# A change to a kernel

A Trainium2 kernel in raw Bass. Each change is traced through the code before it is run; then its result is given, and at the end why.

## The inputs

From the reference program:

~~~python
D_MODEL = 1024
BATCH = 1
SEQ = 128
DEPTH = 2
DEC_BATCH = 1
DEC_SEQ = 512
PAST_LEN = 128
GRID_W = 64
N_HEADS = 16
N_KV_HEADS = 4
HEAD_DIM = D_MODEL // N_HEADS
Q_W = N_HEADS * HEAD_DIM
KV_W = N_KV_HEADS * HEAD_DIM
AXIS_DIM = HEAD_DIM // 2
ROPE_THETA = 10000.0
Q_BLOCK = 128
D_CONV = D_MODEL // 2
CONV_K = 31
N_EXPERTS = 16
N_GROUPS = 4
EXPERTS_PER_GROUP = N_EXPERTS // N_GROUPS
TOP_K = 2
D_EXPERT = D_MODEL // 4
IN_W = Q_W + 2 * KV_W + 2 * D_CONV + 2 * D_MODEL
EPS = 1e-6
kernel_name = "hybrid_prefix_diffusion_gqa_conformer_moe_step"
_drawn_inputs = setup_inputs
def setup_inputs(seed: int = 0) -> dict:
    key = jax.random.key(seed)
    ks = jax.random.split(key, 32)
    f32 = jnp.float32
    def nrm(k, shape, scale):
        return jax.random.normal(k, shape, f32) * scale
    D = D_MODEL
    return {
        'x_prompt': nrm(ks[0], (BATCH, SEQ, D), 1.0),
        'x_sample': nrm(ks[1], (DEC_BATCH, DEC_SEQ, D), 1.0),
        'cache_k': nrm(ks[2], (DEC_BATCH, DEPTH, PAST_LEN, N_KV_HEADS, HEAD_DIM), 1.0),
        'cache_v': nrm(ks[3], (DEC_BATCH, DEPTH, PAST_LEN, N_KV_HEADS, HEAD_DIM), 1.0),
        'c': nrm(ks[4], (DEC_BATCH, D), 1.0),
        'c_ctx': nrm(ks[5], (D,), 1.0),
        'norm1_g': 1.0 + nrm(ks[6], (DEPTH, D), 0.02),
        'w_ada': nrm(ks[7], (DEPTH, D, 6 * D), 0.5 * D ** -0.5),
        'b_ada': nrm(ks[8], (DEPTH, 6 * D), 0.02),
        'w_in': nrm(ks[9], (DEPTH, D, IN_W), D ** -0.5),
        'q_norm_g': 1.0 + nrm(ks[10], (DEPTH, HEAD_DIM), 0.02),
        'k_norm_g': 1.0 + nrm(ks[11], (DEPTH, HEAD_DIM), 0.02),
        'w_attn_o': nrm(ks[12], (DEPTH, Q_W, D), Q_W ** -0.5),
        'conv_w': nrm(ks[13], (DEPTH, CONV_K, D_CONV), CONV_K ** -0.5),
        'conv_b': nrm(ks[14], (DEPTH, D_CONV), 0.02),
        'conv_ln_g': 1.0 + nrm(ks[15], (DEPTH, D_CONV), 0.02),
        'conv_ln_b': nrm(ks[16], (DEPTH, D_CONV), 0.02),
        'w_conv_o': nrm(ks[17], (DEPTH, D_CONV, D), D_CONV ** -0.5),
        'w_out': nrm(ks[18], (DEPTH, D, D), D ** -0.5),
        'norm2_g': 1.0 + nrm(ks[19], (DEPTH, D), 0.02),
        'w_router': nrm(ks[20], (D, N_EXPERTS), D ** -0.5),
        'router_bias': nrm(ks[21], (N_EXPERTS,), 0.01),
        'w_gate': nrm(ks[22], (DEPTH, N_EXPERTS, D, D_EXPERT), D ** -0.5),
        'w_up': nrm(ks[23], (DEPTH, N_EXPERTS, D, D_EXPERT), D ** -0.5),
        'w_down': nrm(ks[24], (DEPTH, N_EXPERTS, D_EXPERT, D), D_EXPERT ** -0.5),
        'final_norm_g': 1.0 + nrm(ks[25], (D,), 0.02),
    }
def setup_inputs(seed=0):
    import zlib
    import numpy as np
    out = dict(_drawn_inputs(seed))
    spreads = {}
    factors = {'cache_k': 3.371,
     'cache_v': 2.797,
     'q_norm_g': 3.439,
     'conv_ln_g': 3.364,
     'conv_ln_b': 6.157,
     'final_norm_g': 2.795}
    for name, (base, spread) in spreads.items():
        noise = np.random.default_rng([zlib.crc32(name.encode()), seed]).standard_normal(out[name].shape)
        drawn = base * np.exp(spread * noise) if base else spread * noise
        out[name] = __import__('jax').numpy.asarray(drawn.astype(out[name].dtype))
    for name, factor in factors.items():
        out[name] = (out[name] * factor).astype(out[name].dtype)
    return out
~~~

## The kernel

This version passes the check below. Parts that the changes do not touch are left out, as marked.

~~~python
from contextlib import ExitStack
import numpy as np
import concourse.bass as bass
from concourse import mybir
F32, F32R = mybir.dt.float32, mybir.dt.float32r
U32, I32 = mybir.dt.uint32, mybir.dt.int32
ALU, ACT, AX = mybir.AluOpType, mybir.ActivationFunctionType, mybir.AxisListType
P = 128
D = 1024
DEPTH = 2
KC = D // P
LT, NT = 4, 5
# ... lines 13 to 21 left out
UNIT = 2048
CW = PAD + NLAT + PAD + PAD + P + PAD
CO = CW - 2 * PAD
CTX0 = NLAT + 2 * PAD
MAXT = (2 * NTOK) // P + NE + 1
SKIP = 1 << 20
# ... lines 28 to 43 stand in the diff
        self.section = "before"
        self.count = {"before": {}, "layer": {}, "after": {}}
        self.events = {}
        self.alias = {}
        self.banks = {}
    def raised(self, sem, event, by):
        n = self.count[self.section].get(sem, 0) + by
        self.count[self.section][sem] = n
        if event is not None:
            assert event not in self.events or self.section == "before", event
            self.events[event] = (sem, self.section, n)
    def order_drains(self):
# ... lines 56 to 64 stand in the diff
        before = self.known.count["before"].get(sem, 0)
        per = self.known.count["layer"].get(sem, 0)
        if section == "before":
            return sem, n
        if section == "after":
            return sem, before + DEPTH * per + n
        if l is None:
            return sem, before + (DEPTH - 1) * per + n
        n += before - (per if previous else 0)
        assert n > 0, event
        return sem, l * per + n
class Counts:
    def __init__(self, ledger, sems):
        self.led, self.sems, self.l, self.steps = ledger, sems, None, 0
    def at(self, *event, previous=False):
        if self.led.known is None:
            return self.sems("uncounted"), 1
        sem, value = self.led.value(event, self.l, previous)
        return self.sems(sem), value
    def up(self, sem, *event, by=1):
        self.led.raised(sem, event or None, by)
        return self.sems(sem), by
    def step(self):
        self.steps += 1
        return self.up("v_step", "v", self.steps)
    def bank(self, name):
        return self.led.banks.get(name, 0) if self.led.known is None else self.led.known.banks[name]
    def filled(self, name):
        return self.up(f"psum_full{self.bank(name)}", "filled", name)
    def drained(self, name):
        return self.up(f"psum_drained{self.bank(name)}", "drained", name)
# ... lines 96 to 99 left out
def _build(nc, io, out, ledger, ctx):
    semd = {}
    def sems(name):
        if name not in semd:
            semd[name] = ctx.enter_context(nc.semaphore(name))
        return semd[name]
    base = (nc.sbuf_base + 63) // 64 * 64
    KB = 1024
    R_RAW = base
    R_W = R_RAW + 16 * KB
    R_Q = R_W + 32 * KB
    R_U = R_Q + 20 * KB
    R_A = R_U + 40 * KB
# ... lines 113 to 115 left out
    def at(name, shape, dt, offset):
        return nc.alloc_sbuf_tensor_at(name, shape, dt, offset=offset)
    def const(name, shape, dt=F32):
        n = int(np.prod(shape[1:])) * 4
        t = at(name, shape, dt, top[0])
        top[0] += (n + 31) // 32 * 32
        assert top[0] <= nc.sbuf_usable_end, name
        return t
    raw = at("raw", [P, 2, UNIT], F32, R_RAW)
    raw_x = [at(f"raw_x{i}", [P, UNIT], F32, R_A + (68 + 8 * i) * KB) for i in range(2)]
    w_hi = at("w_hi", [P, 2, UNIT], F32R, R_W)
    w_lo = at("w_lo", [P, 2, UNIT], F32R, R_W + 16 * KB)
# ... lines 128 to 192 left out
        return t
# ... lines 194 to 200 stand in the diff
    rq = at("rq", [P, 2, LT, DH], F32, R_A + 69 * KB)
# ... lines 202 to 204 left out
    mcol = const("mcol", [P, 2, 2, KC])
    n1col = const("n1col", [P, KC])
# ... lines 207 to 217 left out
    cmax = const("cmax", [P, GQ])
# ... lines 219 to 226 stand in the diff
    rb = const("rb", [P, NE])
# ... lines 228 to 249 left out
    rows = routed("rows", [P, 2, NT, 4], U32)
# ... lines 251 to 253 left out
    wrow = routed("wrow", [P, 1], F32)
# ... lines 255 to 261 stand in the diff
    mod_d = dram("mod_d", (2, 6 * D))
    h_d = dram("h_d", (NTOK, D))
    ha_d = dram("ha_d", (NTOK, D))
# ... lines 265 to 271 left out
        def take(self, name, bank=None):
# ... lines 273 to 276 left out
    fills = Banks()
    MM3 = ((0, 0), (0, 1), (1, 0))
# ... lines 279 to 292 stand in the diff
    @block.tensor
    def _(eng):
        T = Counts(ledger, sems)
        last = {}
        def fill(name, bank=None):
            b = fills.take(name, bank)
            if b in last:
# ... lines 300 to 334 stand in the diff
                    b = fill(("uT", c, part))
                    for i, t in enumerate(tiles):
                        ins = nc.tensor.transpose(ps[:, b, i * P:(i + 1) * P], xn[:, t, c * P:(c + 1) * P], ident[:, :])
# ... lines 338 to 340 left out
            for nu in range(3):
                bs = [fill(("qkv", nu, t)) for t in range(NT)]
                for kh in range(2):
                    n = U_QKV + 2 * nu + kh
                    eng.wait_ge(*T.at("w_lo", n))
# ... lines 346 to 439 left out
            for h in range(NH):
# ... lines 441 to 443 left out
                p_transposes(h, 0)
# ... lines 445 to 465 stand in the diff
                ctx_scores(h + 1)
# ... lines 467 to 475 stand in the diff
                    b = fill(("cvT", t))
                    c0 = t * P if t < LT else CTX0
# ... lines 478 to 480 left out
            for b8 in range(KC):
                if b8 == KC - 1:
                    conv_tokens()
                eng.wait_ge(*T.at("w_lo", gate_units(b8)[0]))
# ... lines 485 to 506 left out
            for nh in range(2):
                bs = [fill(("wo", nh, t)) for t in range(NT)]
                for kh in range(2):
                    n = U_OUT + 2 * nh + kh
                    eng.wait_ge(*T.at("w_lo", n))
                    s = (n) % 2
                    for t in range(NT):
                        for c in range(4):
                            k = kh * 4 + c
                            for w, x in MM3:
                                ins = mm(ps[:, bs[t], :], (m_hi, m_lo)[x][:, k, t * P:(t + 1) * P],
                                         (w_hi, w_lo)[w][:, s, c * 512:(c + 1) * 512],
                                         start=(k == 0 and w + x == 0), stop=(k == 7 and w == 1))
                        if kh == 1:
# ... lines 521 to 528 stand in the diff
                    b = fill(("u2T", t, i), (2 * t + i) % 6)
# ... lines 530 to 534 left out
            for t in range(NT + 1):
                if t < NT:
                    u2_transposes(t)
                if t >= 1:
# ... lines 539 to 543 left out
                    for k in range(KC):
                        ins = mm(ps[:, rbank, (t - 1) * NE:t * NE], u2_t[:, (t - 1) % 2, k, :], wr[:, k, :],
                                 start=(k == 0), stop=(k == KC - 1))
                    if t == NT:
# ... lines 548 to 560 stand in the diff
            eng.sem_inc(sems("passed_T"), 1)
            g0 = eng.value_load(start_i[0:1, NE + 1:NE + 2], min_val=1, max_val=DEPTH * MAXT)
# ... lines 563 to 569 left out
            for e in range(NE):
                eng.wait_ge(*T.at("w_lo", U_MOE + 3 * e + 1))
                eng.sem_inc(sems("passed_T"), 1)
# ... lines 573 to 575 left out
                with eng.Fori(lo, hi) as j:
# ... lines 577 to 590 left out
                    eng.wait_ge(*T.at("w_lo", U_MOE + 3 * e + 2))
# ... lines 592 to 599 left out
    def used(n):
# ... lines 601 to 607 stand in the diff
            return ("filled", (("gtc", "ao")[i % 2], i // 2, 1))
        if n < U_OUT:
            return ("filled", ("co", 2 * (n - U_CO) + 1, 1))
# ... lines 611 to 619 stand in the diff
            return KC * P
        if U_CO <= n < U_OUT:
            return CCH * 256
        return UNIT
    A_hs = h_d.rearrange("(t p) d -> p t d", p=P)
# ... lines 625 to 640 stand in the diff
                    eng.wait_ge(*S.at("drained", ("ao", KC - 1, 1)))
                else:
                    eng.wait_ge(*S.at(*raw_free(n - 4)))
                for i, (dst, src) in enumerate(pieces):
# ... lines 645 to 656 stand in the diff
                    load(n, (r(n, 4), io["w_in"][l, kh * 512:(kh + 1) * 512, nu * 512:(nu + 1) * 512].rearrange("(c p) n -> p c n", p=P)))
            for j in range(CCH):
                n = U_GLU + j
# ... lines 660 to 667 stand in the diff
                           io["w_in"][l, :, c0 + b8 * P:c0 + (b8 + 1) * P].rearrange("(c p) n -> p c n", p=P))
                          for i, c0 in enumerate((GATE0, GATE0 + D))))
# ... lines 670 to 678 left out
            def load_gate_up(e):
                for kh in range(2):
                    n = U_MOE + 3 * e + kh
                    load(n, *((r(n, 4)[:, :, i * DE:(i + 1) * DE],
# ... lines 683 to 690 stand in the diff
                n = U_MOE + 3 * e + 2
                load(n, (r(n, 2), io["w_down"][l, e, :, :].rearrange("(c p) n -> p c n", p=P)))
# ... lines 693 to 699 left out
    def _(eng):
        A = Counts(ledger, sems)
        act = nc.scalar.activation
# ... lines 703 to 718 stand in the diff
                eng.wait_ge(*A.at("w_raw", n))
                act(expert_half(n, 1), raw_of(n), ACT.Copy).then_inc(*A.up("a_hi", "w_hi", n))
            for t in range(NT):
                eng.wait_ge(*A.at("h", t, previous=True))
# ... lines 723 to 725 left out
            eng.wait_ge(*A.at("ss1", NT - 1))
# ... lines 727 to 733 stand in the diff
                    b = A.bank(("uT", c, part))
                    act(u_hi[:, c, c0:c0 + n], ps[:, b, 0:n], ACT.Identity,
                              bias=mcol[:, part, 0, c:c + 1], scale=mcol[:, part, 1, c:c + 1]).then_inc(*A.up("a_u", "u_hi", c, part))
            eng.wait_ge(*A.at("h_stored", NT - 1, previous=True))
            for nu in range(3):
                if nu == 2:
                    eng.wait_ge(*A.at("q_hss"))
                    act(hrs[:, :, 0:NH], hss[:, :, 0:NH], ACT.Sqrt, bias=eps[:, :], scale=1.0 / DH).then_inc(*A.up("a_ss", "q_hstd"))
# ... lines 742 to 780 left out
            def exps(h, t):
# ... lines 782 to 789 left out
                ins = act(probs[:, h % 2, t, :].rearrange("p (a b) -> p a b", a=2), ps[:, b0:b0 + 2, 0:HALF], ACT.Exp,
                          bias=nmax[:, h % 2, t:t + 1], accum_out=rsum[:, h % 2, t:t + 1])
# ... lines 792 to 877 left out
            for c in range(CCH):
                if c >= 2:
                    eng.wait_ge(*A.at("c_lo", c - 2))
                for part, (c0, n) in enumerate(((0, NLAT), (NLAT, P))):
                    eng.wait_ge(*A.at("filled", ("cT", c, part)))
                    b = A.bank(("cT", c, part))
                    act(c_f[:, c % 2, c0:c0 + n], ps[:, b, 0:n], ACT.Silu, bias=lnb[:, c:c + 1], scale=lng[:, c:c + 1]).then_inc(*A.drained(("cT", c, part)))
                eng.wait_ge(*A.at("drained", ("cT", c, 1)))
                act(c_hi[:, c, :], c_f[:, c % 2, :], ACT.Copy).then_inc(*A.up("a_c", "c_hi", c))
            for j in range(N_CO):
                hi(U_CO + j + 2)
                for b8 in (2 * j, 2 * j + 1):
                    eng.wait_ge(*A.at("merged", b8))
# ... lines 891 to 896 stand in the diff
            for i in range(2):
                eng.dma_start(a2_row[:, i, :], mod_d[i:i + 1, SC2:SC2 + D].broadcast_to([P, D])).then_inc(*A.up("rows_in", by=16))
                eng.dma_start(b2_row[:, i, :], mod_d[i:i + 1, SH2:SH2 + D].broadcast_to([P, D])).then_inc(*A.up("rows_in", by=16))
            eng.dma_start(n2_row[:, :], io["norm2_g"][bass.ds(l, 1), :].broadcast_to([P, D])).then_inc(*A.up("rows_in", "n2_in", by=16))
# ... lines 901 to 943 left out
            for e in range(NE):
# ... lines 945 to 952 stand in the diff
                    if e >= 1:
                        eng.wait_ge(sems("gu_full"), n0 + lo + 1)
                        eng.wait_ge(*A.at("w_lo", U_MOE + 3 * (e - 1) + 2))
# ... lines 956 to 960 left out
                else:
                    eng.wait_ge(*A.at("w_lo", U_MOE + 3 * (e - 1) + 2))
# ... lines 963 to 976 left out
            for t in range(NT):
                eng.dma_start(y_in[:, t, :, :], y_d.rearrange("(x t p) d -> t p x d", p=P, x=2)[t]).then_inc(*A.up(f"y_in{t}", "y_in", t, by=16))
    @block.vector
    def _(eng):
        V = Counts(ledger, sems)
        v = nc.vector
        ledger.section = "before"
        v.memset(tbase[:, 0:1], 1.0).then_inc(*V.up("v_pre"))
        v.memset(tbase[:, 1:2], 0.0).then_inc(*V.up("v_pre", "tbase"))
# ... lines 986 to 991 stand in the diff
            def lo(n):
                eng.wait_ge(*V.at("w_hi", n))
                ins = v.tensor_tensor(expert_half(n, 0), raw_of(n), expert_half(n, 1).bitcast(F32), ALU.subtract)
                ins.then_inc(*V.up("v_lo", "w_lo", n))
            eng.wait_ge(*V.at("std1"))
            v.reciprocal(rstd[:, 0:NT], std[:, 0:NT]).then_inc(*V.step())
            eng.wait_ge(*V.at("v", V.steps))
# ... lines 999 to 1024 stand in the diff
                    eng.wait_ge(*V.at("filled", ("uT", c, part)))
# ... lines 1026 to 1028 left out
                    v.tensor_scalar(u_tmp[:, c % 2, c0:c0 + n], ps[:, b, 0:n], mcol[:, part, 1, c:c + 1],
                                               mcol[:, part, 0, c:c + 1], ALU.mult, ALU.add).then_inc(*V.drained(("uT", c, part)))
# ... lines 1031 to 1193 left out
            def output(h):
# ... lines 1195 to 1198 left out
                v.tensor_tensor(o_t[x * DH:(x + 1) * DH, 0:LT, h // 2, :],
                                ps[0:DH, b, :].rearrange("p (t n) -> p t n", t=LT), osb[:, :].rearrange("p (t n) -> p t n", t=LT), ALU.add).then_inc(*V.drained(("O", h)))
# ... lines 1201 to 1206 left out
            for h in range(NH):
                if h + 1 < NH and (h + 1) % 2 == 0:
# ... lines 1209 to 1216 stand in the diff
                probs_lo(h, 2)
                maxima(h + 1, 1)
# ... lines 1219 to 1225 left out
                ctx_normalise(h + 1)
# ... lines 1227 to 1232 stand in the diff
                                      o_hi[:, k, :].rearrange("p (t n) -> p t n", t=NT).bitcast(F32), ALU.subtract).then_inc(*V.up("v_oh", *(("o_split",) if k == KC - 1 else ())))
# ... lines 1234 to 1260 left out
            for b8 in range(KC):
                for k, c in taps[b8 * share:(b8 + 1) * share]:
                    src = glu[:, c, k:k + CO]
# ... lines 1264 to 1422 left out
            src = 1
            for d in (1, 2, 4, 8):
# ... lines 1425 to 1428 left out
                src = dst
# ... lines 1430 to 1444 left out
            for x in range(2):
                v.tensor_copy(rows[:, x, :, 0], tokid[:, :]).then_inc(*V.step())
                v.tensor_scalar(rows[:, x, :, 1], tokid[:, :], float(x * NTOK), None, ALU.add).then_inc(*V.step())
                v.tensor_copy(rows[:, x, :, 2].bitcast(F32), wsel[:, x, :]).then_inc(*V.step())
                v.memset(rows[:, x, :, 3], 0).then_inc(*V.step())
                k = V.steps
            v.tensor_tensor(tbase[:, 1:2], start[:, NE:NE + 1], start[:, NE + 2:NE + 3], ALU.add).then_inc(*V.step())
            v.scalar_tensor_tensor(out=tbase[:, 0:1], in0=start[:, NE:NE + 1], scalar=1.0, in1=start[:, NE + 1:NE + 2], op0=ALU.add, op1=ALU.add).then_inc(*V.step())
# ... lines 1453 to 1460 stand in the diff
            n0 = eng.value_load(start_i[0:1, NE + 2:NE + 3], min_val=0, max_val=DEPTH * MAXT)
# ... lines 1462 to 1496 left out
        V.l = None
        ledger.section = "after"
# ... lines 1499 to 1507 left out
        A = Counts(ledger, sems)
        ledger.section = "after"
# ... lines 1510 to 1517 left out
    def _(eng):
        G = Counts(ledger, sems)
        g_ = nc.gpsimd
        ledger.section = "before"
        def dma(dst, src, sem, *event):
            eng.dma_start(dst, src).then_inc(*G.up(sem, *event, by=16))
        dma(craw[:, :, :], io["c_cols"], "g_in", "c_loaded")
        dma(h_cur[:, :, :], io["x_all"].rearrange("(t p) d -> p t d", p=P), "x_in", "x_in")
        dma(wr[:, :, :], io["w_router"].rearrange("(c p) e -> p c e", p=P), "g_in2")
# ... lines 1527 to 1532 stand in the diff
        g_.memset(tri[:, :], 1.0).then_inc(*G.up("g_c", "tri0"))
        g_.memset(ye[:, :], 0.0).then_inc(*G.up("g_c"))
        eng.wait_ge(*G.at("tri0"))
        eng.sem_inc(sems("passed_G"), 1)
        g_.affine_select(out=tri[:, :], in_=tri[:, :], compare_op=ALU.is_ge, fill=0.0, base=-1, pattern=[[1, P]], channel_multiplier=-1).then_inc(*G.up("g_c", "tri"))
        g_.affine_select(out=ident[:, :], in_=ident[:, :], compare_op=ALU.not_equal, fill=1.0, base=0, pattern=[[-1, P]], channel_multiplier=1).then_inc(*G.up("g_c", "ident_g"))
        g_.iota(iot[:, :], pattern=[[1, NE]], base=0, channel_multiplier=0, allow_small_or_imprecise_dtypes=True).then_inc(*G.up("g_c"))
        g_.iota(grpof[:, :], pattern=[[1, NG], [0, EPG]], base=0, channel_multiplier=0, allow_small_or_imprecise_dtypes=True).then_inc(*G.up("g_c"))
        g_.iota(tokid[:, :], pattern=[[P, NT]], base=0, channel_multiplier=1, allow_small_or_imprecise_dtypes=True).then_inc(*G.up("g_c"))
        g_.memset(blank[:, :, :], 0).then_inc(*G.up("g_c", "blank0"))
        eng.wait_ge(*G.at("blank0"))
        eng.sem_inc(sems("passed_G"), 1)
# ... lines 1545 to 1551 stand in the diff
            eng.dma_start(tab_d.rearrange("(p g) f -> p g f", p=P)[:, g, :], blank[:, g, :]).then_inc(sems("y_sent"), 16)
# ... lines 1553 to 1583 stand in the diff
                k = size(n)
                g_.tensor_tensor(w_lo[:, n % 2, 0:k], raw[:, n % 2, 0:k], w_hi[:, n % 2, 0:k].bitcast(F32), ALU.subtract).then_inc(*G.up("g_lo", "w_lo", n))
# ... lines 1586 to 1594 left out
            eng.sem_inc(sems("passed_G"), 1)
            eng.wait_ge(*G.at("std1"))
            eng.sem_inc(sems("passed_G"), 1)
            dma(kr[:, 0, :], io["cache_k"][0, l].rearrange("s h d -> s (h d)"), "cache")
            dma(vr[:, 0, :], io["cache_v"][0, l].rearrange("s h d -> s (h d)"), "cache", "cache_loaded")
# ... lines 1600 to 1613 stand in the diff
            dma(out["new_v"][0, l].rearrange("s h d -> s (h d)"), vr[:, 5, :], "out_kv", "kv_out")
# ... lines 1615 to 1632 stand in the diff
            eng.sem_inc(sems("passed_G"), 1)
            eng.wait_ge(*G.at("blanked"))
            eng.sem_inc(sems("passed_G"), 1)
            for x in range(2):
                for t in range(NT):
                    eng.indirect_dma_start(out=tab_d, out_offset=bass.IndirectOffsetOnAxis(ap=slot_u[:, x, t:t + 1], axis=0),
                                                 in_=rows[:, x, t, :], in_offset=None, bounds_check=MAXT * P - 1, oob_is_err=False).then_inc(*G.up("tab_st", "tab_row", x, t, by=16))
            eng.wait_ge(*G.at("tab_row", 1, NT - 1))
            eng.sem_inc(sems("passed_G"), 1)
# ... lines 1642 to 1644 left out
            eng.sem_inc(sems("passed_G"), 1)
            eng.wait_ge(*G.at("u2_out"))
# ... lines 1647 to 1654 stand in the diff
                eng.wait_ge(sems(sem), value)
                eng.sem_inc(sems("passed_G"), 1)
            def gather(j):
                at_j = tab[:, bass.ds(j, 1), 0] if not isinstance(j, int) else tab[:, j:j + 1, 0]
                g_.tensor_copy(gidx[:, :], at_j).then_inc(sems("g_idx"), 1)
# ... lines 1660 to 1682 left out
                eng.sem_inc(sems("passed_G"), 1)
                dma(h_d[t * P:(t + 1) * P, :], h_cur[:, t, :], "h_st", "h_stored", t)
        ledger.section = "after"
        G.l = None
# ... lines 1687 to 1689 left out
            eng.sem_inc(sems("passed_G"), 1)
# ... lines 1691 to 1695 left out
        eng.sem_inc(sems("passed_G"), 1)
        eng.wait_ge(*G.at("y_out", NT - 1))
        eng.sem_inc(sems("passed_G"), 1)
        eng.wait_ge(*G.at("kv_out"))
        eng.sem_inc(sems("passed_G"), 1)
# ... lines 1701 to 1711 left out
def kernel(**inputs):
# ... lines 1713 to 1729 left out
    def program(ledger):
        nc = bacc.Bacc("TRN2", target_bir_lowering=False, num_devices=1)
        io = {k: nc.dram_tensor(f"in_{k}", x.shape, mybir.dt.from_np(x.dtype), kind="ExternalInput").ap() for k, x in arrays.items()}
# ... lines 1733 to 1741 left out
~~~

## The check

Each version is built for the chip and then run in the instruction-level simulator with its race detector on. The run must end, and the outputs must be finite and agree with the reference within bounds. A version can fail by a data race, a semaphore race, a deadlock, NaN or inf, wrong values, a read of memory that it has not written, or a refusal by the build. The simulator fills memory that was never written with NaN and refuses most reads of bytes that still belong to an earlier tile. The race detector takes semaphore waits and drains, with what follows from them, as order. Queue order serves between TensorE's matmuls and transposes, except in the row-tile case below; on another engine it does not order a compute instruction's write after an earlier compute instruction's read, whatever the distance. It also counts as data races, when nothing orders them, two engines on one PSUM bank and 32-partition quadrant, reads included; two matmuls from different row tiles of one tiling mode into one bank and quadrant; and two Pool instructions in which different Q7 cores both read or both write the same 16 partitions, the cores being counted from each operand's start partition. A wait on an engine's compute instruction covers its earlier compute instructions. Most reads of SBUF or PSUM bytes last written under another tensor's name are refused, padding included.

## Change 1, to the kernel above

~~~diff
--- before.py
+++ after.py
@@ -28,16 +28,20 @@
 Q0, K0, GA0, GB0 = 0, QW, QW + 2 * KVW, QW + 2 * KVW + DC
 GATE0 = QW + 2 * KVW + 2 * DC
 SH1, SC1, G1, SH2, SC2, G2 = (i * D for i in range(6))
-N_ADA1, N_QKV, N_GLU, N_ADA2, N_GATE, N_CO, N_OUT, N_ADA3 = 8, 6, 4, 12, 16, 4, 4, 4
-U_QKV = N_ADA1
+N_QKV, N_GLU, N_ADA, N_GATE, N_CO, N_OUT = 6, 4, 24, 16, 4, 4
+U_QKV = 0
 U_GLU = U_QKV + N_QKV
-U_ADA2 = U_GLU + N_GLU
-U_GATE = U_ADA2 + N_ADA2
+U_ADA = U_GLU + N_GLU
+U_GATE = U_ADA + N_ADA
 U_CO = U_GATE + N_GATE
 U_OUT = U_CO + N_CO
-U_ADA3 = U_OUT + N_OUT
-U_MOE = U_ADA3 + N_ADA3
+U_MOE = U_OUT + N_OUT
 N_UNITS = U_MOE + 3 * NE
+MODW = 4 * 512
+NJ = MODW // 512
+MOD_ORDER = (1, 2, 0)
+ADA_OF_HEAD = ([0, 1], [2], [3, 4], [5], [6, 7], [8], [9, 10], [11], [12, 13], [14, 15],
+               [16, 17], [18], [19, 20], [21], [22, 23], [])
 class Ledger:
     def __init__(self, known=None):
         self.known = known
@@ -56,9 +60,9 @@
         n = {}
         for name, b in self.banks.items():
             if ("drained", name) in self.events:
-                n[b] = n.get(b, 0) + 1
                 sem, section, _ = self.events["drained", name]
-                self.events["drained", name] = (sem, section, n[b])
+                n[section, b] = n.get((section, b), 0) + 1
+                self.events["drained", name] = (sem, section, n[section, b])
     def value(self, event, l, previous):
         event = self.known.alias.get(event, event)
         sem, section, n = self.known.events[event]
@@ -194,7 +198,7 @@
     ident = const("ident", [P, P])
     ones = const("ones", [P, P])
     tri = const("tri", [P, P])
-    cs = const("cs", [P, 2, KC])
+    cs = const("cs", [P, KC, 32])
     craw = const("craw", [P, 2, KC])
     cosr = const("cosr", [P, LT, DH])
     sinr = const("sinr", [P, LT, DH])
@@ -219,8 +223,8 @@
     csum = const("csum", [P, GQ])
     bst = const("bst", [P, NT, 6])
     bag = const("bag", [P, NT, 2])
-    adab = at("adab", [2, 2, 512], F32, R_W + 24 * KB)
-    mrow = at("mrow", [2, 2, 512], F32, R_W + 28 * KB)
+    adab = at("adab", [P, 2, 512], F32, R_W + 24 * KB)
+    mrow = at("mrow", [P, 2, 512], F32, R_W + 28 * KB)
     osb = const("osb", [DH, NLAT])
     oscb = const("oscb", [DH, P])
     wr = const("wr", [P, KC, NE])
@@ -255,7 +259,6 @@
     ctxp = const("ctxp", [P, 2, P])
     cpt_hi = const("cpt_hi", [P, 2, P], F32R)
     cpt_lo = const("cpt_lo", [P, 2, P], F32R)
-    mrt = const("mrt", [32, P])
     ps = ctx.enter_context(nc.psum_tensor("ps", [P, 8, 512], F32))
     def dram(name, shape, dt=F32):
         return nc.dram_tensor(name, shape, dt, kind="Internal").ap()
@@ -279,14 +282,13 @@
     def ALIAS(event, of):
         ledger.alias[event] = of
     def slot_of(n):
-        return (n + 2) % 4 if n < U_QKV else n % 2 if n < U_MOE else (n - U_MOE + 2) % 4
+        return n % 2 if n < U_MOE else (n - U_MOE + 2) % 4
+    def raw_slot(s):
+        return raw[:, s, :] if s < 2 else raw_x[s - 2][:, :]
     def raw_of(n):
-        s = slot_of(n)
-        return raw[:, s, :] if s < 2 else raw_x[s - 2][:, :]
-    def ada_unit(u):
-        if u < N_ADA1:
-            return u
-        return U_ADA2 + u - N_ADA1 if u < N_ADA1 + N_ADA2 else U_ADA3 + u - N_ADA1 - N_ADA2
+        return raw_slot(slot_of(n))
+    def mod_slot(g):
+        return 0 if g == "first" else MOD_ORDER.index(g) % 2
     def gate_units(b):
         return U_GATE + 2 * b, U_GATE + 2 * b + 1
     block = ctx.enter_context(nc.Block())
@@ -300,35 +302,36 @@
                 eng.wait_ge(*T.at("drained", last[b]))
             last[b] = name
             return b
+        mm = nc.tensor.matmul
+        def ada(g, k, src, ready):
+            b = fill(("ada", g), 7) if k == 0 else fills.of["ada", g]
+            eng.wait_ge(*ready)
+            for j in range(NJ):
+                ins = mm(ps[32 * j:32 * j + 32, b, :], cs[:, k, :], src[:, j * 512:(j + 1) * 512], start=(k == 0), stop=(k == KC - 1))
+            if k < KC - 1:
+                ins.then_inc(*T.up("ada_used", "ada_used", g, k))
+            else:
+                ins.then_inc(*T.filled(("ada", g)))
+        def mod_columns(g):
+            b = fill(("mT", g))
+            eng.wait_ge(*T.at("drained", ("ada", g)))
+            for m in range(4):
+                ins = nc.tensor.transpose(ps[:, b, m * P:(m + 1) * P], mrow[:, mod_slot(g), m * P:(m + 1) * P], ident[:, :])
+            ins.then_inc(*T.filled(("mT", g)))
         ledger.section = "before"
         eng.wait_ge(*T.at("ident"))
         eng.wait_ge(*T.at("cs"))
+        for k in range(KC):
+            ada("first", k, raw_slot(k % 4), T.at("w_first", k))
+        mod_columns("first")
         for name in ("y_full", "gu_full"):
             eng.sem_inc(sems(name), 1)
         ledger.section = "layer"
-        mm = nc.tensor.matmul
         with eng.Fori(0, DEPTH) as l:
             T.l = l
-            def ada(u, rows, bank=None):
-                j, kh = divmod(u, 2)
-                b = fill(("ada", j), bank) if kh == 0 and rows[0] == 0 else fills.of["ada", j]
-                if rows[0] == 0:
-                    eng.wait_ge(*T.at("w_raw", ada_unit(u)))
-                for c in rows:
-                    k = kh * 4 + c
-                    ins = mm(ps[0:2, b, :], cs[:, :, k], raw_of(ada_unit(u))[:, c * 512:(c + 1) * 512], start=(k == 0), stop=(k == 7))
-                if rows[-1] == 3:
-                    if kh == 0:
-                        ins.then_inc(*T.up("ada_used", "ada_used", u))
-                    else:
-                        ins.then_inc(*T.filled(("ada", j)))
-            for u in range(N_ADA1):
-                ada(u, range(4))
-            b = fill(("mcol",))
-            eng.wait_ge(*T.at("mrt"))
-            eng.sem_inc(sems("passed_T"), 1)
-            ins = nc.tensor.transpose(ps[:, b, 0:32], mrt[:, :], ident[0:32, 0:32])
-            ins.then_inc(*T.filled(("mcol",)))
+            def ada_of(u):
+                g, k = divmod(u, KC)
+                ada(MOD_ORDER[g], k, raw_of(U_ADA + u), T.at("w_raw", U_ADA + u))
             eng.wait_ge(*T.at("xn"))
             for c in range(KC):
                 for part, tiles in ((0, range(LT)), (1, (LT,))):
@@ -445,21 +448,18 @@
                 p_transposes(h, 1)
                 if h:
                     ctx_values(h - 1)
-                u = N_ADA1 + h
-                modulating = u < N_ADA1 + N_ADA2
-                if modulating:
-                    ada(u, (0,), 7)
+                units = ADA_OF_HEAD[h]
+                if len(units) > 0:
+                    ada_of(units[0])
                 scores(h + 1, 0)
                 p_transposes(h, 2)
                 values(h, 0)
                 scores(h + 1, 1)
-                if modulating:
-                    ada(u, (1,))
                 p_transposes(h, 3)
                 values(h, 1)
                 scores(h + 1, 2)
-                if modulating:
-                    ada(u, (2,))
+                if len(units) > 1:
+                    ada_of(units[1])
                 p_transposes(h, 4)
                 values(h, 2)
                 scores(h + 1, 3)
@@ -467,9 +467,8 @@
                 ctx_transpose(h)
                 values(h, 3)
                 values(h, 4)
-                if modulating:
-                    ada(u, (3,))
             ctx_values(NH - 1)
+            mod_columns(0)
             def conv_tokens():
                 eng.wait_ge(*T.at("cv"))
                 for t in range(NT):
@@ -521,8 +520,6 @@
                             ins.then_inc(*T.filled(("wo", nh, t)))
                     if kh == 0:
                         ins.then_inc(*T.up("w_used", "w_used", n))
-            for u in range(N_ADA1 + N_ADA2, N_ADA1 + N_ADA2 + 2):
-                ada(u, range(4), 7)
             def u2_transposes(t):
                 eng.wait_ge(*T.at("u2", t))
                 for i in range(2):
@@ -548,13 +545,11 @@
                         ins.then_inc(*T.filled(("router",)))
                     else:
                         ins.then_inc(*T.up("u2t_used", "u2t_used", t - 1))
-            ada(N_ADA1 + N_ADA2 + 2, range(4), 0)
             eng.wait_ge(*T.at("mask"))
             b = fill(("place",))
             mm(ps[:, b, 0:NT * NE], tri[:, :], cnt[:, :, :].rearrange("p t e -> p (t e)"), start=True, stop=True)
             ins = mm(ps[:, b, 256:256 + NT * NE], ones[:, :], cnt[:, :, :].rearrange("p t e -> p (t e)"), start=True, stop=True)
             ins.then_inc(*T.filled(("place",)))
-            ada(N_ADA1 + N_ADA2 + 3, range(4), 0)
             for b in range(8):
                 eng.wait_ge(*T.at("drained", last[b]))
             eng.wait_ge(*T.at("starts"))
@@ -601,7 +596,7 @@
         if n < U_GLU:
             i = n - U_QKV
             return ("w_used", n) if i % 2 == 0 else ("filled", ("qkv", i // 2, NT - 1))
-        if n < U_ADA2:
+        if n < U_ADA:
             return ("filled", ("ga", n - U_GLU, 1))
         if n < U_CO:
             i = n - U_GATE
@@ -611,9 +606,9 @@
         i = n - U_OUT
         return ("w_used", n) if i % 2 == 0 else ("filled", ("wo", i // 2, NT - 1))
     def raw_free(n):
-        if n < U_QKV or U_ADA2 <= n < U_GATE or U_ADA3 <= n < U_MOE:
-            u = [ada_unit(u) for u in range(N_ADA1 + N_ADA2 + N_ADA3)].index(n)
-            return ("ada_used", u) if u % 2 == 0 else ("filled", ("ada", u // 2))
+        if U_ADA <= n < U_GATE:
+            g, k = divmod(n - U_ADA, KC)
+            return ("ada_used", MOD_ORDER[g], k) if k < KC - 1 else ("filled", ("ada", MOD_ORDER[g]))
         return ("w_lo", n)
     def size(n):
         if U_GATE <= n < U_CO and (n - U_GATE) % 2 == 1:
@@ -625,16 +620,22 @@
     @block.sync
     def _(eng):
         S = Counts(ledger, sems)
+        ledger.section = "before"
+        for k in range(KC):
+            if k >= 4:
+                eng.wait_ge(*S.at("ada_used", "first", k - 4))
+            eng.dma_start(raw_slot(k % 4), io["w_ada"][0, k * P:(k + 1) * P, 0:MODW]).then_inc(*S.up(f"w_first{k % 4}", "w_first", k, by=16))
         ledger.section = "layer"
         with eng.Fori(0, DEPTH) as l:
             S.l = l
             def load(n, *pieces):
-                if n < 4:
-                    eng.wait_ge(*S.at("w_lo", N_UNITS - 4 + n, previous=True))
-                elif n < U_QKV:
-                    eng.wait_ge(*S.at(*raw_free(n - 4)))
+                if n < 2:
+                    eng.wait_ge(*S.at("w_lo", N_UNITS - 2 + n, previous=True))
+                    eng.wait_ge(*S.at("ada_used", "first", 4 + n))
                 elif n < U_MOE:
                     eng.wait_ge(*S.at(*raw_free(n - 2)))
+                    if n >= U_ADA + 2 * KC and n < U_GATE:
+                        eng.sem_inc(sems("passed_S"), 1)
                 elif n < U_MOE + 2:
                     eng.wait_ge(*S.at("filled", ("cT", CCH - 1, 1)))
                     eng.sem_inc(sems("passed_S"), 1)
@@ -645,12 +646,6 @@
                     eng.dma_start(dst, src).then_inc(*S.up(f"w_raw{slot_of(n)}", *(("w_raw", n) if i == len(pieces) - 1 else ()), by=16))
             def r(n, c):
                 return raw_of(n)[:, 0:size(n) if n < U_MOE else UNIT].rearrange("p (c n) -> p c n", c=c)
-            def load_ada(u):
-                j, kh = divmod(u, 2)
-                n = ada_unit(u)
-                load(n, (r(n, 4), io["w_ada"][l, kh * 512:(kh + 1) * 512, j * 512:(j + 1) * 512].rearrange("(c p) n -> p c n", p=P)))
-            for u in range(N_ADA1):
-                load_ada(u)
             for nu in range(3):
                 for kh in range(2):
                     n = U_QKV + 2 * nu + kh
@@ -660,8 +655,11 @@
                 load(n, *((r(n, KC)[:, :, i * P:(i + 1) * P],
                            io["w_in"][l, :, c0 + j * P:c0 + (j + 1) * P].rearrange("(c p) n -> p c n", p=P))
                           for i, c0 in enumerate((GA0, GB0))))
-            for u in range(N_ADA1, N_ADA1 + N_ADA2):
-                load_ada(u)
+            for u in range(N_ADA):
+                g, k = divmod(u, KC)
+                of = l if MOD_ORDER[g] else DEPTH - 1 - l
+                c0 = MOD_ORDER[g] * MODW
+                load(U_ADA + u, (raw_of(U_ADA + u), io["w_ada"][of, k * P:(k + 1) * P, c0:c0 + MODW]))
             for b8 in range(KC):
                 n = gate_units(b8)[0]
                 load(n, *((r(n, KC)[:, :, i * P:(i + 1) * P],
@@ -683,8 +681,6 @@
                                io[w][l, e, kh * 512:(kh + 1) * 512, :].rearrange("(c p) n -> p c n", p=P))
                               for i, w in enumerate(("w_gate", "w_up"))))
             load_gate_up(0)
-            for u in range(N_ADA1 + N_ADA2, N_ADA1 + N_ADA2 + N_ADA3):
-                load_ada(u)
             for e in range(NE):
                 if e > 0:
                     load_gate_up(e)
@@ -703,16 +699,16 @@
         ledger.section = "before"
         eng.wait_ge(*A.at("eps"))
         eng.wait_ge(*A.at("c_loaded"))
-        act(cs[:, :, :], craw[:, :, :], ACT.Silu).then_inc(*A.up("a_pre", "cs"))
+        act(cs[:, :, 0:2].rearrange("p k i -> p i k"), craw[:, :, :], ACT.Silu).then_inc(*A.up("a_pre", "cs"))
         ledger.section = "layer"
         with eng.Fori(0, DEPTH) as l:
             A.l = l
             def hi(n):
-                if n >= U_ADA3:
+                if n >= U_MOE:
                     return
                 eng.wait_ge(*A.at("w_raw", n))
                 if n >= U_QKV + 2:
-                    eng.wait_ge(*A.at(*used(n - 2 if n >= U_GATE + 2 or n < U_GATE else n - 2 - N_ADA2)))
+                    eng.wait_ge(*A.at(*used(n - 2 if n >= U_GATE + 2 or n < U_GATE else n - 2 - N_ADA)))
                 k = size(n)
                 act(w_hi[:, n % 2, 0:k], raw[:, n % 2, 0:k], ACT.Copy).then_inc(*A.up("a_hi", "w_hi", n))
             def hi_expert(n):
@@ -727,7 +723,7 @@
             act(std[:, 0:NT], ssq[:, 0:NT], ACT.Sqrt, bias=eps[:, :], scale=1.0 / D).then_inc(*A.up("a_ss", "std1"))
             for n in range(U_QKV, U_QKV + 2):
                 hi(n)
-            eng.wait_ge(*A.at("acol"))
+            eng.wait_ge(*A.at("acol", previous=True))
             for c in range(KC):
                 for part, (c0, n) in enumerate(((0, NLAT), (NLAT, P))):
                     eng.wait_ge(*A.at("filled", ("uT", c, part)))
@@ -891,6 +887,8 @@
                     act(m_hi[:, b8, :], m_t[:, b8, :], ACT.Copy).then_inc(*A.up("a_m", "m_hi", b8))
             eng.wait_ge(*A.at("filled", ("co", KC - 1, 1)))
             eng.wait_ge(*A.at("m_lo", KC - 1))
+            eng.wait_ge(*A.at("mod_out", 1))
+            eng.wait_ge(*A.at("mod_out", 2))
             for i in range(2):
                 eng.dma_start(g1_row[:, i, :], mod_d[i:i + 1, G1:G1 + D].broadcast_to([P, D])).then_inc(*A.up("rows_in", by=16))
             eng.dma_start(h_in[:, :, :], A_hs).then_inc(*A.up("rows_in", "h_in", by=16))
@@ -945,8 +943,6 @@
                 lo = eng.value_load(start_i[0:1, e:e + 1], min_val=0, max_val=MAXT - 2)
                 hi_g = eng.value_load(start_i[0:1, e + 1:e + 2], min_val=0, max_val=MAXT - 2)
                 if e == 1:
-                    for j in (10, 11):
-                        eng.wait_ge(*A.at("mod_out", j))
                     for i in range(2):
                         eng.dma_start(g2_row[:, i, :], mod_d[i:i + 1, G2:G2 + D].broadcast_to([P, D])).then_inc(*A.up("g2_in", "g2_in", i, by=16))
                 if e + 1 < NE:
@@ -986,6 +982,25 @@
         eng.sem_inc(*V.up("v_lo", by=4))
         eng.wait_ge(*V.at("x_in"))
         eng.sem_inc(*V.up("v_h", by=NT))
+        def modulation(g):
+            eng.wait_ge(*V.at("filled", ("ada", g)))
+            b = V.bank(("ada", g))
+            eng.wait_ge(*V.at("ada_bias", g))
+            if g == 0:
+                eng.wait_ge(*V.at("mod_out", 1))
+            v.tensor_tensor(mrow[:, mod_slot(g), :], ps[:, b, :], adab[:, mod_slot(g), :], ALU.add).then_inc(*V.drained(("ada", g)))
+        def mod_columns(g, scaled):
+            eng.wait_ge(*V.at("filled", ("mT", g)))
+            b = V.bank(("mT", g))
+            v.tensor_copy(mcol[:, :, :, :].rearrange("p i x (h m) -> p i (x h) m", m=4),
+                          ps[:, b, :].rearrange("p (m j i) -> p i j m", m=4, j=NJ)[:, 0:2, :, :]).then_inc(*V.drained(("mT", g)))
+            eng.wait_ge(*V.at("drained", ("mT", g)))
+            eng.wait_ge(*V.at(scaled))
+            for i in range(2):
+                ins = v.scalar_tensor_tensor(out=mcol[:, i, 1, :], in0=mcol[:, i, 1, :], scalar=1.0, in1=n1col[:, :], op0=ALU.add, op1=ALU.mult)
+                ins.then_inc(*V.up("v_acol", *((("acol",) if g == 0 else ("acol_first",)) if i == 1 else ())))
+        modulation("first")
+        mod_columns("first", "n1_first")
         ledger.section = "layer"
         with eng.Fori(0, DEPTH) as l:
             V.l = l
@@ -999,26 +1014,7 @@
             for t in range(NT):
                 ins = v.tensor_scalar(xn[:, t, :], h_cur[:, t, :], rstd[:, t:t + 1], None, ALU.mult)
                 ins.then_inc(*V.up("v_xn", *(("xn",) if t == NT - 1 else ())))
-            def modulation(j):
-                eng.wait_ge(*V.at("filled", ("ada", j)))
-                b = V.bank(("ada", j))
-                eng.wait_ge(*V.at("ada_bias", j))
-                if j >= 2:
-                    eng.wait_ge(*V.at("mod_out", j - 2))
-                v.tensor_tensor(mrow[:, j % 2, :], ps[0:2, b, :], adab[:, j % 2, :], ALU.add).then_inc(*V.drained(("ada", j)))
-            for j in range(4):
-                modulation(j)
-            eng.wait_ge(*V.at("filled", ("mcol",)))
-            b = V.bank(("mcol",))
-            eng.wait_ge(*V.at("n1_loaded"))
-            v.tensor_copy(mcol[:, :, :, :].rearrange("p a b c -> p (a b c)"), ps[:, b, 0:32]).then_inc(*V.drained(("mcol",)))
-            eng.wait_ge(*V.at("drained", ("mcol",)))
-            v.tensor_scalar(mcol[:, :, 1, :], mcol[:, :, 1, :], 1.0, None, ALU.add).then_inc(*V.step())
-            eng.wait_ge(*V.at("v", V.steps))
-            for i in range(2):
-                ins = v.tensor_tensor(mcol[:, i, 1, :], mcol[:, i, 1, :], n1col[:, :], ALU.mult)
-                ins.then_inc(*V.up("v_acol", *(("acol",) if i == 1 else ())))
-            eng.wait_ge(*V.at("acol"))
+            eng.wait_ge(*V.at("acol", previous=True))
             for c in range(KC):
                 for part, (c0, n) in enumerate(((0, NLAT), (NLAT, P))):
                     eng.wait_ge(*V.at("u_hi", c, part))
@@ -1209,8 +1205,8 @@
                     q_lo((h + 1) // 2)
                 probs_lo(h, 0)
                 probs_lo(h, 1)
-                if h % 2 == 0 and 2 <= h <= 12:
-                    modulation(3 + h // 2)
+                if h in (5, 10, 15):
+                    modulation(MOD_ORDER[h // 5 - 1])
                 if h:
                     ctx_output(h - 1)
                 maxima(h + 1, 0)
@@ -1227,6 +1223,7 @@
                 ctx_lo(h)
                 output(h)
             ctx_output(NH - 1)
+            mod_columns(0, "n1_loaded")
             for k in range(KC):
                 eng.wait_ge(*V.at("o_hi", k))
                 v.tensor_tensor(o_lo[:, k, :].rearrange("p (t n) -> p t n", t=NT), o_t[:, :, k, :],
@@ -1453,8 +1450,6 @@
             k2 = V.steps
             ALIAS(("rank",), ("v", k2))
             eng.wait_ge(*V.at("v", k2))
-            modulation(10)
-            modulation(11)
             eng.wait_ge(*V.at("u2_out"))
             eng.sem_inc(sems("passed_V"), 1)
             g0 = eng.value_load(start_i[0:1, NE + 1:NE + 2], min_val=1, max_val=DEPTH * MAXT)
@@ -1527,6 +1522,7 @@
         dma(rb[:, :], io["router_bias"].rearrange("(a e) -> a e", a=1).broadcast_to([P, NE]), "g_in2")
         dma(cosr[:, :, :], io["cos"].rearrange("(t p) d -> p t d", p=P), "g_in2")
         dma(sinr[:, :, :], io["sin"].rearrange("(t p) d -> p t d", p=P), "g_in2", "wr_loaded")
+        g_.memset(cs[:, :, :], 0.0).then_inc(*G.up("g_c"))
         g_.memset(eps[:, :], EPS).then_inc(*G.up("g_c", "eps"))
         g_.memset(ident[:, :], 0.0).then_inc(*G.up("g_c", "id0"))
         g_.memset(ones[:, :], 1.0).then_inc(*G.up("g_c", "ones"))
@@ -1545,7 +1541,20 @@
         g_.memset(blank[:, :, 1:2], SKIP).then_inc(*G.up("g_c", "blank1"))
         eng.wait_ge(*G.at("blank1"))
         eng.sem_inc(sems("passed_G"), 1)
-        g_.memset(mrt[:, :], 0.0).then_inc(*G.up("g_c", "ident"))
+        g_.memset(adab[:, :, :], 0.0).then_inc(*G.up("g_c", "ident"))
+        eng.wait_ge(*G.at("ident"))
+        eng.sem_inc(sems("passed_G"), 1)
+        def bias(g, of):
+            src = io["b_ada"][of, (0 if g == "first" else g) * MODW:((0 if g == "first" else g) + 1) * MODW].rearrange("(j n) -> j n", j=NJ)
+            for i in range(2):
+                dma(adab[i:P:32, mod_slot(g), :], src, f"ada_b{g}", *(("ada_bias", g) if i else ()))
+        def modulation(g):
+            eng.wait_ge(*G.at("drained", ("ada", g)))
+            eng.sem_inc(sems("passed_G"), 1)
+            for i in range(2):
+                dma(mod_d[i, g * MODW:(g + 1) * MODW].rearrange("(j n) -> j n", j=NJ), mrow[i:P:32, mod_slot(g), :], f"mod_st{g}", *(("mod_out", g) if i else ()))
+        bias("first", 0)
+        dma(n1col[:, :], io["n1_cols"][0], "g_n1f", "n1_first")
         for t in range(NT):
             dma(h_d[t * P:(t + 1) * P, :], io["x_all"][t * P:(t + 1) * P, :], "h_st")
         for g in (slice(0, 1), slice(1, MAXT)):
@@ -1553,31 +1562,17 @@
         ledger.section = "layer"
         with eng.Fori(0, DEPTH) as l:
             G.l = l
-            def bias(j):
-                if j >= 2:
-                    eng.wait_ge(*G.at("drained", ("ada", j - 2)))
-                    eng.sem_inc(sems("passed_G"), 1)
-                for i in range(2):
-                    dma(adab[i:i + 1, j % 2, :], io["b_ada"][bass.ds(l, 1), j * 512:(j + 1) * 512], f"ada_b{j % 2}", *(("ada_bias", j) if i else ()))
-            def modulation(j):
-                eng.wait_ge(*G.at("drained", ("ada", j)))
-                eng.sem_inc(sems("passed_G"), 1)
-                dma(mod_d[:, j * 512:(j + 1) * 512], mrow[:, j % 2, :], f"mod_st{j % 2}", "mod_out", j)
-            bias(0)
-            bias(1)
-            dma(n1col[:, :], io["n1_cols"][l], "g_n1", "n1_loaded")
-            for j in range(4):
-                modulation(j)
-                if j + 2 < 4:
-                    bias(j + 2)
-            eng.wait_ge(*G.at("mod_out", 2))
+            eng.wait_ge(*G.at("acol", previous=True))
             eng.sem_inc(sems("passed_G"), 1)
-            eng.wait_ge(*G.at("mod_out", 3))
-            eng.sem_inc(sems("passed_G"), 1)
-            for i in range(2):
-                dma(mrt[i * 16:(i + 1) * 16, :], mod_d[i, 0:2 * D].rearrange("(r p) -> r p", p=P), "mrt", *(("mrt",) if i else ()))
+            dma(n1col[:, :], io["n1_cols"][DEPTH - 1 - l], "g_n1", "n1_loaded")
             def lo(n):
                 eng.wait_ge(*G.at("w_hi", n))
+                if n == U_QKV + 1:
+                    eng.wait_ge(*G.at("filled", ("mT", "first")))
+                    eng.sem_inc(sems("passed_G"), 1)
+                if n == U_GATE + 1:
+                    eng.wait_ge(*G.at("filled", ("mT", 0)))
+                    eng.sem_inc(sems("passed_G"), 1)
                 if n >= U_MOE:
                     g_.tensor_tensor(expert_half(n, 0), raw_of(n), expert_half(n, 1).bitcast(F32), ALU.subtract).then_inc(*G.up("g_lo", "w_lo", n))
                     return
@@ -1600,14 +1595,14 @@
             eng.wait_ge(sems("y_sent"), 32)
             eng.sem_inc(sems("passed_G"), 1)
             dma(tab_d.rearrange("(p g) f -> p g f", p=P), blank[:, :, :], "g_blank", "blanked")
-            for n in range(U_QKV + 2, U_ADA2):
+            for n in range(U_QKV + 2, U_ADA):
                 lo(n)
             eng.wait_ge(*G.at("h_stored", NT - 1, previous=True))
             eng.sem_inc(sems("passed_G"), 1)
-            eng.wait_ge(*G.at(*used(U_ADA2 - 1)))
+            eng.wait_ge(*G.at(*used(U_ADA - 1)))
             eng.sem_inc(sems("passed_G"), 1)
-            bias(4)
-            bias(5)
+            bias(1, l)
+            bias(2, l)
             eng.wait_ge(*G.at("k_done", LT))
             eng.sem_inc(sems("passed_G"), 1)
             dma(out["new_k"][0, l].rearrange("s h d -> s (h d)"), kr[:, 5, :], "out_kv")
@@ -1615,18 +1610,11 @@
             eng.wait_ge(*G.at("kv_out"))
             eng.sem_inc(sems("passed_G"), 1)
             g_.memset(ssq[:, 6:7], 0.0).then_inc(*G.up("g_c", "kv_free"))
-            for j in range(4, 10):
-                modulation(j)
-                if j + 2 < 10:
-                    bias(j + 2)
-            eng.wait_ge(*G.at("mod_out", 8))
-            eng.wait_ge(*G.at("mod_out", 9))
-            for n in range(U_GATE, U_ADA3):
+            modulation(1)
+            bias(0, DEPTH - 1 - l)
+            modulation(2)
+            for n in range(U_GATE, U_MOE):
                 lo(n)
-            eng.wait_ge(*G.at(*used(U_ADA3 - 1)))
-            eng.sem_inc(sems("passed_G"), 1)
-            bias(10)
-            bias(11)
             for n in range(U_MOE, U_MOE + 2):
                 lo(n)
             eng.wait_ge(*G.at("rank"))
@@ -1647,8 +1635,6 @@
             eng.sem_inc(sems("passed_G"), 1)
             eng.wait_ge(*G.at("ha_out"))
             eng.sem_inc(sems("passed_G"), 1)
-            modulation(10)
-            modulation(11)
             g0 = eng.value_load(start_i[0:1, NE + 1:NE + 2], min_val=1, max_val=DEPTH * MAXT)
             n0 = eng.value_load(start_i[0:1, NE + 2:NE + 3], min_val=0, max_val=DEPTH * MAXT)
             def wait_apart(sem, value):
~~~

### Trace

Step 1, the hunks in order.
- Constants: the ada units become 24, each one K-chunk of 128 rows by 2048 columns. U_QKV = 0, U_GLU = 6, U_ADA = 10, U_GATE = 34, U_CO = 50, U_OUT = 54, U_MOE = 58.
- `order_drains` counts per (section, bank).
- `cs` becomes [P, KC, 32]. `adab` and `mrow` grow from 2 to 128 partitions at the same offsets. `mrt` goes.
- `slot_of`, `raw_slot` and `mod_slot` are new or altered.
- TensorE: `ada` writes four 32-partition column tiles of bank 7, `mod_columns` does four transposes, and a "first" pass runs before the loop.
- `used` and `raw_free` are renumbered.
- Sync: w_first loads, and `load` for n < 2.
- ScalarE: `cs` write, `hi` bounds, `acol` with previous, mod_out waits.
- VectorE: `modulation` and `mod_columns` rewritten, reading all 128 partitions.
- Pool: `cs` memset, one `adab` memset before the loop, strided bias and mod_d DMAs, new waits in `lo`.

Step 2, the constants. `ADA_OF_HEAD` holds units 0 to 23 in order over 15 heads. Group 1 ends at unit 7 (head 4), group 2 at 15 (head 9), group 0 at 23 (head 14). Vector drains at h = 5, 10 and 15, after each end. The next group's first fill of bank 7 waits for "drained" of the earlier one: unit 8 is in head 5 after its probability transposes 0 and 1. Vector runs `probs_lo(h, 0)` and `probs_lo(h, 1)` before `modulation`, so no circle shows in the printed lines.

Step 3, `cs`. Does the matmul read 32 columns of which only two are set? `g_.memset(cs[:, :, :], 0.0)` precedes the eps memset on Pool, and ScalarE waits "eps", whose count on `g_c` covers the earlier increment. Then it writes columns 0:2, and TensorE waits "cs". All 32 columns are written under the name cs.

Step 4, the column tiles. Outputs start at partitions 0, 32, 64 and 96, bank 7, M = 32, N = 512. `start=(k == 0)` clears bits in one bank and the quadrants written; the Trainium skill's PSUM page makes groups in different quadrants of a bank independent. Column tiles may share a bank, and K = 128 gives one row tile. Legal, and all 128 partitions of the bank get data.

Step 5, the column mapping. Transposed block m gives `ps[p, m*128 + 32j + i]` = mod[i, j*512 + m*128 + p]. The view "(m j i) -> i j m" with 0:2 goes to `mcol[p, i, x, h*4+m]`, j = 2x + h. For x = 1, h = 0, m = 0: column 1024 + p, which is SC1 chunk 0. Right.

Step 6, `acol` with previous. The before part raises `v_acol` by 2 and a layer by 2. Value = 2 + 2 − 2 = 2 at l = 0, and 4 at l = 1. The first wait is met by the pre-loop result, the second by layer 0's `mod_columns(0)`. At l = 0 group 0 uses `DEPTH - 1 - l` = 1, the next layer.

Step 7, raw slots on the first trip. w_first chunks 0 to 7 use slots 0 to 3 twice. Load n = 0 waits "ada_used first 4", n = 1 waits 5; those are the last users of slots 0 and 1. Later ada units use slots 0 and 1 through `raw_free(n - 2)`. The neighbours of raw_x slots 2 and 3 (beyond rq) are partly left out; chunks 6 and 7 are read by TensorE before "mT first" is filled, and `lo(U_QKV + 1)` waits for that.

Step 8, who owns the `adab` bytes? `w_lo` starts at R_W + 16 KB with 8 KB a slot, so slot 1 covers R_W + 24 KB to 32 KB. `adab` is at R_W + 24 KB, 4096 bytes per partition, and `mrow` at R_W + 28 KB. Both now lie under slot 1 on all 128 partitions.
Before the loop: memset of all `adab` to 0, then `bias("first", 0)` writes `adab[i:P:32, 0, :]`, rows 0, 32, 64, 96 and 1, 33, 65, 97. Vector's `modulation("first")` reads `adab[:, 0, :]`, all 128 rows, each last written under adab. This one is in order.
Then `lo(1)`, after the "mT first" wait, writes `w_lo[:, 1, 0:2048]` on all partitions. n = 3, 5, 7 and 9 do likewise, `size` being UNIT there. The order against the first read is sound, but the zeros are gone.

Step 9, the read in layer 0. Pool waits `used(U_ADA - 1)` and issues `bias(1, l)`: two DMAs into `adab[i:P:32, 0, :]`, 8 rows of 128. `bias(2, l)` does the same in slot 1. No printed layer line writes the other 120 rows under adab: the only memset of `adab` is in the before section. Lines 1586 to 1594 and 1600 to 1613 are partly unseen, but they come before the two bias calls, around the last w_lo writes; the run from `lo(n)` for n up to 9 to `bias(1, l)` is printed.
At h = 5 Vector runs `v.tensor_tensor(mrow[:, mod_slot(g), :], ps[:, b, :], adab[:, mod_slot(g), :], ALU.add)` with all 128 partitions. Rows 2 to 31, 34 to 63 and so on hold low halves written as `w_lo[:, 1, :]` by unit 9. Is this closed by the values not mattering? The columns i ≥ 2 are indeed dropped by `[:, 0:2]` and by the strided mod_d store. The check, however, refuses most reads of bytes last written under another tensor's name, whether used or not. Both tensors come from separate `at(...)` calls with names "adab" and "w_lo". The suspicion stands. The old [2, ...] tile was filled whole by its two bias DMAs, so the old code never read foreign rows.

Step 10, remaining places. `mrow` is written whole by Vector before the transposes and the mod_d DMA read it, so it does not share the fault. `modulation(0)` waits "mod_out 1" before rewriting mrow slot 0. Slot 1 of w_lo is next written at U_GATE + 1, which waits "mT 0"; that follows the drain of group 0, and mod_out 1 and 2 are awaited by ScalarE before the row loads. The strided partition in the DMAs is dim 0, as the skill's DMA page demands. `n1col` is reloaded only after `acol` previous, past its last read. SBUF growth is 960 bytes for cs less 512 for mrt; the total cannot be formed.

Step 11, weighing. No printed line points to a build refusal or to a fault in the pre-loop pass. The first and certain fault is Vector's `modulation(1)` in layer 0, which reads 120 partitions of `adab` slot 0 that still belong to `w_lo`. It holds on every schedule, since the bias DMAs fill only 8 rows. The forecast is a refused read of another tensor's bytes; values would otherwise have come out right.

Verdict before the run: it reads memory that it has not written, or goes out of bounds (chance of passing: 7 in 100).

### Result

The version read memory that it had not written, or went out of bounds.

~~~text
RuntimeError: Attempt to read data for sbuf tensor adab_145 (id: 102) accessed memory that's potentially conflicting with
  - w_lo_53 (line 121, 
~~~

## Trying a fix

Steps 8 and 9 found it: `adab_145` is `adab`, `w_lo_53` the low halves; the cut message names no instruction. Rows untouched by `bias` must be cleared each layer after `used(U_ADA - 1)`. Separately, `lo(U_OUT + 1)` overwrites `mrow` slot 1 without Pool awaiting `mod_out` 2, whose wait the change dropped.

~~~diff
--- before.py
+++ after.py
@@ -1602,4 +1602,7 @@
             eng.wait_ge(*G.at(*used(U_ADA - 1)))
             eng.sem_inc(sems("passed_G"), 1)
+            g_.memset(adab[:, :, :], 0.0).then_inc(*G.up("g_adab", "adab0"))
+            eng.wait_ge(*G.at("adab0"))
+            eng.sem_inc(sems("passed_G"), 1)
             bias(1, l)
             bias(2, l)
@@ -1614,4 +1617,6 @@
             bias(0, DEPTH - 1 - l)
             modulation(2)
+            eng.wait_ge(*G.at("mod_out", 2))
+            eng.sem_inc(sems("passed_G"), 1)
             for n in range(U_GATE, U_MOE):
                 lo(n)
~~~

The memset gives all 128 rows of both slots to `adab` after the last reader of `w_lo` slot 1, and the bias DMAs follow its wait; no `w_lo` write reaches slot 1 before `mT 0`. The second wait orders the store of `mrow` slot 1 before unit 55 writes 8 KB there. No SBUF is added, one semaphore is. The remaining risk is a hidden race around raw slots 2 and 3, whose neighbours are partly left out. Chance of passing: 77 in 100.

The patched version deadlocked.

~~~text
DeadlockException: Deadlock detected!
simulate(): machine quiescent with 13 timeline(s) still parked — deadlock:
  Core 0: SP waits for PE, PE waits for ACT, ACT waits for SP.
  The program has branches, so an instruction said to be still to come may never run.
  Core 0: SP is stuck at I-17731 (FusedRegOps, just before kernel.py:646): psum_full7 (Sem107) is 9 and must be >= 10. PE I-262 (Matmult, kernel.py:340) adds 1 on each pass of its loop, and PE is stuck in that loop at I-3051; 19 more instructions would add to it.
  Core 0: PE is stuck at I-3051 (Matmult, kernel.py:415): psum_drained4 (Sem123) is 41 and must be >= 42. ACT I-7974 (Activation, kernel.py:744) adds 1 on each pass of its loop, and ACT is stuck in that loop at I-9528; 58 more instructions would add to it.
[cut]
~~~

### A second try, on top of the first

The refused `adab` read is gone; a deadlock that it hid now shows, in a message cut after two chains. SP waits for `psum_full7` to reach 10 from 9. That is likely `raw_free(U_ADA + 23)` before the load of `U_GATE + 1`, the last group's `filled`, which `ADA_OF_HEAD` puts in head 14 after `scores(15, 2)`. ACT waits for SP, likely in a left-out `hi(U_GATE + 1)`; PE, stuck at line 415, needs `psum_drained4` at 42, which VectorE's `probs_lo(14, 0)` must raise from 41 behind ACT's work. The base kernel finished its modulating units in head 11, so the move to head 14 closed the circle. Unit 22 in head 14 evidently completed. One repair is to finish unit 23 before head 14; packing units 18 to 23 into heads 11 to 13 does so and leaves the Vector drains at 5, 10 and 15.

~~~diff
--- before.py
+++ after.py
@@ -42,5 +42,5 @@
 MOD_ORDER = (1, 2, 0)
 ADA_OF_HEAD = ([0, 1], [2], [3, 4], [5], [6, 7], [8], [9, 10], [11], [12, 13], [14, 15],
-               [16, 17], [18], [19, 20], [21], [22, 23], [])
+               [16, 17], [18, 19], [20, 21], [22, 23], [], [])
 class Ledger:
     def __init__(self, known=None):
~~~

Unit 22 in head 14 came after the probability transposes 0 and 1 there. Unit 23 now ends in head 13 before `scores(14, 3)`, so SP can load `U_GATE + 1` without the work ACT withholds. Order and number of units stay, as do all counts per layer. What remains is a fault past the attention heads, such as a race around the columns made for the next layer, which neither run reached. Chance of passing: 76 in 100.

The patched version passed the check.

With all three hunks in place the version passed, though it was not run on a chip. The memset of the first try ends the refused read, and the new `ADA_OF_HEAD` ends the deadlock. It gives up the change's spread of units 18 to 23; heads 14 and 15 now carry none. The deadlock message prints one circle of three engines and is cut after the entries of two of them, not after "two chains"; `hi(U_GATE + 1)` was a guess at left-out lines, so ACT's part in the circle is inferred. The `mod_out` 2 wait was never tested alone.

## Why change 1 failed

The rule comes from the check: most reads of bytes last written under another tensor's name are refused. In the earlier passing kernel `adab` had 2 rows, both filled by the bias DMAs before each read. That the refused read is `modulation(1)` in layer 0 is likely.

By the code only the checker objects to the stale rows: they hold finite low halves, and their columns are dropped by `[:, 0:2, :, :]` and by the strided `mod_d` store (not run on a chip).

The second fault goes by another rule: when a load waits for a matmul, no engine may wait for that load ahead of work that the matmul, or an instruction before it in TensorE's queue, waits for. The base kernel met it, the last unit loaded before the gate units ending in head 11.

The trace in hindsight. Steps 8 and 9 decided the refused read; the 8 and 120 recount correctly.

Step 2 closed too early with "no circle shows in the printed lines". It looked at the drains of bank 7 and not at the loads of the gate units, which wait through `raw_free(n - 2)` for units 22 and 23 in head 14. The first patched version kept that placing and deadlocked. So step 11's "values would otherwise have come out right" does not hold either: with the refused read gone, the run did not reach its end.

Step 10 closes too lightly with "mod_out 1 and 2 are awaited by ScalarE before the row loads". Those waits stand after `hi(U_CO + j + 2)`, which at j = 3 is unit 55, so in the printed lines they do not hold back Pool's slot-1 `w_lo` write for unit 55, a full 2048 elements over `mrow`, against the `mod_out` 2 DMA's read. The patched version adds a Pool wait there, but no run showed the race.

The runs do not single out the step 7 and step 9 remarks that rest on left-out lines. Step 9 also counts lines 1600 to 1613 as partly unseen and ahead of the bias calls; the diff prints them whole, and the bias calls stand among them.

To carry over. When a tile that shares bytes with another tensor grows to more partitions and is filled by strided DMAs inside a loop, count the rows refilled on each trip against the rows read; a memset before the loop does not survive the other tensor's next write. When work is moved later in a loop, also follow the loads that wait for it to the engines that need them.
